# A change to a kernel

A Trainium2 kernel in Tile. Each change is traced through the code before it is run; then its result is given, and at the end why.

## The inputs

From the reference program:

~~~python
D_MODEL = 1024
BATCH = 1
SEQ = 512
DEPTH = 2
HEAD_DIM = 64
ROPE_THETA = 10000.0
NORM_EPS = 1e-6
BLOCK = 128
A_HEADS = 6
IDX_HEADS = 8
IDX_DIM = 64
TOPK_MAX = 256
B_GROUPS = ((128, 1), (512, 4), (2048, 16))
B_HEADS_PER_GROUP = 4
B_HEADS = B_HEADS_PER_GROUP * len(B_GROUPS)
C_HEADS = 8
C_KV_HEADS = 2
C_WINDOW = 128
N_BRANCHES = 3
D_FF = 4 * D_MODEL
IN_WIDTHS = (A_HEADS * HEAD_DIM, HEAD_DIM, HEAD_DIM,
             IDX_HEADS * IDX_DIM, IDX_DIM, IDX_HEADS,
             B_HEADS * HEAD_DIM, B_HEADS * HEAD_DIM, B_HEADS * HEAD_DIM,
             C_HEADS * HEAD_DIM, C_KV_HEADS * HEAD_DIM, C_KV_HEADS * HEAD_DIM,
             N_BRANCHES * D_MODEL)
IN_WIDTH = sum(IN_WIDTHS)
kernel_name = "hybrid_gated_dsa_dilated_sinkswa"
_drawn_inputs = setup_inputs
def setup_inputs(seed: int = 0) -> dict:
    key = jax.random.key(seed)
    ks = jax.random.split(key, 15)
    def normal(k, shape, scale):
        return jax.random.normal(k, shape, jnp.float32) * scale
    def gain(k, shape):
        return 1.0 + 0.05 * jax.random.normal(k, shape, jnp.float32)
    x = normal(ks[0], (BATCH, SEQ, D_MODEL), 1.0)
    positions = jnp.tile(jnp.arange(SEQ, dtype=jnp.int32)[None, :], (BATCH, 1))
    return {
        "x": x,
        "positions": positions,
        "attn_norm": gain(ks[1], (DEPTH, D_MODEL)),
        "w_in": normal(ks[2], (DEPTH, D_MODEL, IN_WIDTH), D_MODEL ** -0.5),
        "idx_k_norm": gain(ks[3], (DEPTH, IDX_DIM)),
        "sinks": normal(ks[4], (DEPTH, C_HEADS), 0.5),
        "w_a": normal(ks[5], (DEPTH, A_HEADS * HEAD_DIM, D_MODEL), (A_HEADS * HEAD_DIM) ** -0.5),
        "w_b": normal(ks[6], (DEPTH, B_HEADS_PER_GROUP * HEAD_DIM, D_MODEL), (B_HEADS_PER_GROUP * HEAD_DIM) ** -0.5),
        "w_c": normal(ks[7], (DEPTH, C_HEADS * HEAD_DIM, D_MODEL), (C_HEADS * HEAD_DIM) ** -0.5),
        "w_o": normal(ks[8], (DEPTH, D_MODEL, D_MODEL), D_MODEL ** -0.5),
        "mlp_norm": gain(ks[9], (DEPTH, D_MODEL)),
        "w_up": normal(ks[10], (DEPTH, D_MODEL, D_FF), D_MODEL ** -0.5),
        "w_down": normal(ks[11], (DEPTH, D_FF, D_MODEL), D_FF ** -0.5),
        "final_norm": gain(ks[12], (D_MODEL,)),
    }
def setup_inputs(seed=0):
    import zlib
    import numpy as np
    out = dict(_drawn_inputs(seed))
    spreads = {}
    factors = {'idx_k_norm': 3.559, 'sinks': 8.0}
    for name, (base, spread) in spreads.items():
        noise = np.random.default_rng([zlib.crc32(name.encode()), seed]).standard_normal(out[name].shape)
        drawn = base * np.exp(spread * noise) if base else spread * noise
        out[name] = __import__('jax').numpy.asarray(drawn.astype(out[name].dtype))
    for name, factor in factors.items():
        out[name] = (out[name] * factor).astype(out[name].dtype)
    return out
~~~

## The kernel

This version passes the check below.

~~~python
import math
from fractions import Fraction
from contextlib import ExitStack
from itertools import chain
import numpy as np
import concourse.bacc as _bacc
import concourse.bass as bass
import concourse.tile as tile
from concourse import mybir
from concourse._compat import with_exitstack
from concourse.bass_utils import run_bass_kernel_spmd
from concourse.masks import make_identity
F32 = mybir.dt.float32
F32R = mybir.dt.float32r
BF16 = mybir.dt.bfloat16
I32 = mybir.dt.int32
AF = mybir.ActivationFunctionType
ALU = mybir.AluOpType
P = 128
T = 512
NT = 4
D = 1024
NK = 8
HD = 64
DEPTH = 2
EPS = 1e-6
NEG = -1.0e30
TAKEN = -3.0e38
TOPK = 128
SC = 0.125
OFF_A, OFF_IQ, OFF_IK = 0, 512, 1024
OFF_BQ, OFF_BK, OFF_BV = 1096, 1864, 2632
OFF_CQ, OFF_CK = 3400, 3912
OFF_G = 4168
def f32(ap):
    return ap.bitcast(F32)
class Trunk:
    def __init__(self, ctx, tc, ins, out, dbg=None):
        self.tc, self.nc, self.ins, self.out = tc, tc.nc, ins, out
        self.dbg = dbg or {}
        pool = lambda n, **kw: ctx.enter_context(tc.tile_pool(name=n, **kw))
        self.cp = pool("cp", bufs=1)
        self.sb = pool("sb", bufs=2)
        self.ps = pool("ps", bufs=2, space=bass.MemoryType.PSUM)
        self.dr = pool("dr", bufs=1, space=bass.MemoryType.DRAM)
        self.n = 0
    def uid(self, s):
        self.n += 1
        return f"{s}_{self.n}"
    BUFS = dict(a=17, raw=2, hi=5, lo=5, t=6, sg=4, pt=3, lg=3, st=24, mb=3)
    def st(self, shape, tag, dt=F32, bufs=None):
        return self.sb.tile(shape, dt, tag=tag, name=self.uid(tag), bufs=bufs or self.BUFS[tag])
    def arena(self, shape, dt=F32R):
        return self.st(shape, "a", dt)
    def psum(self, shape, tag):
        return self.ps.tile(shape, F32, tag=tag, name=self.uid("ps" + tag),
                            bufs=dict(g=3, l=2, t=2, o=1)[tag])
    def dump(self, name, ap):
        if name in self.dbg:
            self.nc.sync.dma_start(self.dbg[name], ap)
    def consts(self):
        nc, cp = self.nc, self.cp
        self.ident = cp.tile([P, P], F32, name="ident")
        make_identity(nc, self.ident)
        w = self.st([P, 4, P], "t")
        nc.gpsimd.memset(w, 0.0)
        le, gt, ge, d16 = (w[:, i, :] for i in range(4))
        tri = lambda o, pat, cm, base: nc.gpsimd.affine_select(
            out=o, in_=o, pattern=[[pat, P]], compare_op=ALU.is_ge, fill=NEG,
            base=base, channel_multiplier=cm)
        tri(le, -1, 1, 0)
        tri(gt, 1, -1, -1)
        tri(ge, 1, -1, 0)
        it = self.st([P, P], "t", I32)
        nc.gpsimd.iota(it, pattern=[[-1, P]], base=P, channel_multiplier=1)
        nc.vector.tensor_scalar(it, it, 3, None, op0=ALU.bitwise_and)
        nc.vector.tensor_copy(d16, it)
        nc.vector.tensor_scalar(d16, d16, 0.5, NEG, op0=ALU.is_gt, op1=ALU.mult)
        tri(d16, -1, 1, 0)
        self.m_le = cp.tile([P, P], BF16, name="m_le")
        nc.vector.tensor_copy(self.m_le, le)
        self.m_c = cp.tile([P, 2, P], BF16, name="m_c")
        self.m_b0 = cp.tile([P, 2, P], BF16, name="m_b0")
        self.m_b1 = cp.tile([P, 2, P], BF16, name="m_b1")
        for m, x, y in ((self.m_c, gt, le), (self.m_b0, ge, le), (self.m_b1, le, d16)):
            nc.vector.tensor_copy(m[:, 0, :], x)
            nc.vector.tensor_copy(m[:, 1, :], y)
        self.mhalf = cp.tile([P, 1], F32, name="mhalf")
        nc.gpsimd.memset(self.mhalf, -0.5)
        sel = cp.tile([4, 2, P], F32, name="sel")
        nc.gpsimd.memset(sel, 1.0)
        for pr in range(2):
            s2 = sel[:, pr, :]
            nc.gpsimd.affine_select(out=s2, in_=s2, pattern=[[1, P]], compare_op=ALU.is_ge,
                                    fill=0.0, base=pr * P, channel_multiplier=-64)
            nc.gpsimd.affine_select(out=s2, in_=s2, pattern=[[-1, P]], compare_op=ALU.is_ge,
                                    fill=0.0, base=63 - pr * P, channel_multiplier=64)
        self.sel = cp.tile([4, 2, P], F32R, name="selr")
        nc.vector.tensor_copy(self.sel, sel)
    def rope_tables(self):
        nc, cp = self.nc, self.cp
        pos = cp.tile([P, NT], I32, name="pos")
        nc.sync.dma_start(pos, self.ins["positions"].rearrange("o (b p) -> p (o b)", p=P))
        posf = cp.tile([P, NT], F32, name="posf")
        nc.vector.tensor_copy(posf, pos)
        inv = cp.tile([P, 32], F32, name="inv")
        vals = (10000.0 ** (-np.arange(32) / 32)).astype(np.float32)
        for i in range(32):
            nc.gpsimd.memset(inv[:, i : i + 1], float(vals[i]))
        n = NT * 32
        ft = lambda: self.st([P, n], "t")
        v = nc.vector
        ang = self.arena([P, n], F32)
        for b in range(NT):
            v.tensor_scalar(ang[:, b * 32 : b * 32 + 32], inv, posf[:, b : b + 1], None, op0=ALU.mult)
        whole = self.arena([P, n], I32)
        v.tensor_copy(whole, ang)
        wf = self.arena([P, n], F32)
        v.tensor_copy(wf, whole)
        s3 = self.arena([P, n], F32)
        v.tensor_tensor(s3, ang, wf, op=ALU.subtract)
        v.tensor_scalar(s3, s3, float(np.float32(1 / (2 * math.pi))), None, op0=ALU.mult)
        s1 = self.arena([P, n], F32)
        s2 = self.arena([P, n], F32)
        inv2pi = Fraction(INV_2PI_NUM, 1 << 160)
        for j in range(4):
            c = (inv2pi * (1 << (8 * j))) % 1
            c1 = Fraction(int(c * (1 << 12)), 1 << 12)
            c2 = Fraction(int((c - c1) * (1 << 24)), 1 << 24)
            c3 = c - c1 - c2
            pi = self.st([P, n], "t", I32)
            if j == 0:
                v.tensor_scalar(pi, whole, 255, None, op0=ALU.bitwise_and)
            elif j < 3:
                v.tensor_scalar(pi, whole, 8 * j, 255, op0=ALU.arith_shift_right, op1=ALU.bitwise_and)
            else:
                v.tensor_scalar(pi, whole, 24, None, op0=ALU.arith_shift_right)
            pf = ft()
            v.tensor_copy(pf, pi)
            if j == 0:
                v.tensor_scalar(s1, pf, float(c1), None, op0=ALU.mult)
                v.tensor_scalar(s2, pf, float(c2), None, op0=ALU.mult)
            else:
                v.scalar_tensor_tensor(s1, pf, float(c1), s1, op0=ALU.mult, op1=ALU.add)
                v.scalar_tensor_tensor(s2, pf, float(c2), s2, op0=ALU.mult, op1=ALU.add)
            v.scalar_tensor_tensor(s3, pf, float(c3), s3, op0=ALU.mult, op1=ALU.add)
        def frac(x):
            xi = self.st([P, n], "t", I32)
            v.tensor_copy(xi, x)
            xf = ft()
            v.tensor_copy(xf, xi)
            v.tensor_tensor(x, x, xf, op=ALU.subtract)
        def wrap(x):
            g = ft()
            v.tensor_scalar(g, x, 0.5, None, op0=ALU.is_gt)
            v.tensor_tensor(x, x, g, op=ALU.subtract)
            g = ft()
            v.tensor_scalar(g, x, -0.5, None, op0=ALU.is_lt)
            v.tensor_tensor(x, x, g, op=ALU.add)
        frac(s1)
        wrap(s1)
        v.tensor_tensor(s2, s2, s3, op=ALU.add)
        v.tensor_tensor(s1, s1, s2, op=ALU.add)
        wrap(s1)
        self.cos = cp.tile([P, NT, 64], F32, name="cos")
        self.sin = cp.tile([P, NT, 64], F32, name="sin")
        two_pi = float(np.nextafter(np.float32(2 * math.pi), np.float32(0)))
        s1v = s1.rearrange("p (b d) -> p b d", d=32)
        nc.scalar.activation(self.sin[:, :, 32:64], s1v, AF.Sin, scale=two_pi)
        nc.vector.tensor_scalar(self.sin[:, :, 0:32], self.sin[:, :, 32:64], -1.0, None, op0=ALU.mult)
        v.tensor_scalar(s1, s1, 0.25, None, op0=ALU.add)
        wrap(s1)
        for h in range(2):
            nc.scalar.activation(self.cos[:, :, h * 32 : h * 32 + 32], s1v, AF.Sin, scale=two_pi)
    def norm(self, h, gb):
        nc = self.nc
        ss = self.st([P, 1], "st")
        junk = self.arena([P, D], F32)
        nc.scalar.activation(junk, h, AF.Square, accum_out=ss)
        ms = self.st([P, 1], "st")
        nc.vector.tensor_scalar(ms, ss, 1.0 / D, EPS, op0=ALU.mult, op1=ALU.add)
        rs = self.st([P, 1], "st")
        nc.gpsimd.tensor_tensor(rs, ms, self.mhalf, op=ALU.pow)
        u = junk
        nc.vector.scalar_tensor_tensor(u, h, rs, gb, op0=ALU.mult, op1=ALU.mult)
        return u
    def gain(self, ap):
        gb = self.arena([P, D], F32)
        self.nc.sync.dma_start(gb, ap.partition_broadcast(P))
        return gb
    def norm_T(self, h, gb, tb, uT):
        nc = self.nc
        u = self.norm(h, gb)
        for half in range(2):
            ps = self.psum([P, 4, P], "t")
            for i in range(4):
                k = half * 4 + i
                nc.tensor.transpose(ps[:, i, :], u[:, k * P : (k + 1) * P], self.ident)
            hi = uT["hi"][:, half * 4 : half * 4 + 4, tb * P : (tb + 1) * P]
            lo = uT["lo"][:, half * 4 : half * 4 + 4, tb * P : (tb + 1) * P]
            nc.scalar.copy(hi, ps)
            nc.vector.tensor_tensor(lo, ps, f32(hi), op=ALU.subtract)
    def load(self, parts, width):
        nc = self.nc
        raw = self.st([P, 1024], "raw")
        for dst, src in parts:
            nc.sync.dma_start(dst(raw), src)
        hi = self.st([P, 1024], "hi", F32R)
        lo = self.st([P, 1024], "lo", F32R)
        nc.scalar.copy(hi[:, :width], raw[:, :width])
        nc.vector.tensor_tensor(lo[:, :width], raw[:, :width], f32(hi[:, :width]), op=ALU.subtract)
        return hi, lo
    def load_chunk(self, w, k0, nk, cols):
        n = sum(c for _, c in cols)
        out = []
        for k in range(k0, k0 + nk, 2):
            parts = []
            off = 0
            for c0, c in cols:
                def dst(raw, off=off, c=c):
                    return raw[:, : 2 * n].rearrange("p (k n) -> p k n", k=2)[:, :, off : off + c]
                parts.append((dst, w[k * P : (k + 2) * P, c0 : c0 + c].rearrange("(k p) n -> p k n", p=P)))
                off += c
            hi, lo = self.load(parts, 2 * n)
            for i in range(2):
                out.append((hi[:, i * n : (i + 1) * n], lo[:, i * n : (i + 1) * n]))
        return out
    def mm3(self, out, lhs, rhs, start, stop):
        nc = self.nc
        (lh, ll), (rh, rl) = lhs, rhs
        nc.tensor.matmul(out, lh, rh, start=start, stop=False)
        nc.tensor.matmul(out, lh, rl, start=False, stop=False)
        nc.tensor.matmul(out, ll, rh, start=False, stop=stop)
    def gemm_tok(self, uT, w, cols, tbs, evac):
        n = sum(c for _, c in cols)
        wk = self.load_chunk(w, 0, NK, cols)
        for tb in tbs:
            ps = self.psum([P, T], "g")
            for k in range(NK):
                lhs = tuple(uT[x][:, k, tb * P : (tb + 1) * P] for x in ("hi", "lo"))
                self.mm3(ps[:, :n], lhs, wk[k], k == 0, k == NK - 1)
            evac(tb, ps)
            yield
    def rope(self, src, tb, nh, dup=1):
        nc = self.nc
        x = src.rearrange("p (h two d) -> p h two d", two=2, d=32)
        c = self.cos[:, tb : tb + 1, :].to_broadcast([P, nh, 64])
        s = self.sin[:, tb : tb + 1, :].rearrange("p o (two d) -> p o two d", two=2).to_broadcast([P, nh, 2, 32])
        t1 = self.st([P, T], "t")
        t2 = self.st([P, T], "t")
        v1 = t1[:, : nh * 64].rearrange("p (h d) -> p h d", d=64)
        v2 = t2[:, : nh * 64].rearrange("p (h two d) -> p h two d", two=2, d=32)
        nc.vector.tensor_tensor(v1, src.rearrange("p (h d) -> p h d", d=64), c, op=ALU.mult)
        nc.vector.tensor_tensor(v2, x[:, :, ::-1, :], s, op=ALU.mult)
        v2 = t2[:, : nh * 64].rearrange("p (h d) -> p h d", d=64)
        if dup == 1:
            nc.vector.tensor_tensor(v1, v1, v2, op=ALU.add)
            return t1
        o = self.st([P, T], "t")
        ov = o[:, : nh * dup * 64].rearrange("p (h e d) -> p h e d", e=dup, d=64)
        nc.vector.tensor_tensor(
            ov, v1.unsqueeze(2).to_broadcast([P, nh, dup, 64]),
            v2.unsqueeze(2).to_broadcast([P, nh, dup, 64]), op=ALU.add)
        return o
    def transposes(self, src, n):
        ps = self.psum([P, 4, P], "t")
        for i in range(n):
            self.nc.tensor.transpose(ps[:, i, :], src[:, i * P : (i + 1) * P], self.ident)
        return ps
    def stack_q(self, roped, nh):
        nc = self.nc
        q = self.arena([P, 8, P])[:, :nh, :]
        np_ = nh // 2
        ps = self.transposes(roped, np_)
        for e in range(2):
            src = ps[e * 64 : e * 64 + 64, :np_, :]
            hi = q[0:64, e::2, :]
            nc.scalar.copy(hi, src)
            nc.vector.tensor_tensor(q[64:128, e::2, :], src, f32(hi), op=ALU.subtract)
        return q
    def dup_k(self, roped, n, tb, dst):
        nc = self.nc
        ps = self.transposes(roped, n)
        for i in range(n):
            hi = dst[i][:, 0, tb * P : (tb + 1) * P]
            nc.scalar.copy(hi, ps[:, i, :])
            nc.vector.tensor_tensor(dst[i][:, 1, tb * P : (tb + 1) * P], ps[:, i, :], f32(hi), op=ALU.subtract)
    def stack_v(self, src, dst):
        nc = self.nc
        nc.scalar.copy(dst[:, 0:64], src)
        nc.vector.tensor_tensor(dst[:, 64:128], src, f32(dst[:, 0:64]), op=ALU.subtract)
    def qk(self, out, q, k, c0, n):
        nc = self.nc
        nc.tensor.matmul(out, q, k[:, 0, c0 : c0 + n], start=True, stop=False)
        nc.tensor.matmul(out, q, k[:, 1, c0 : c0 + n], start=False, stop=True)
    def softmax(self, ps_list, masks, n, init=None, sink=None, normalize=True):
        nc = self.nc
        nh = len(ps_list)
        lg = self.st([P, 1024], "lg")
        nm = self.st([P, 4], "st")
        den = self.st([P, 4], "st")
        for i, ps in enumerate(ps_list):
            li = lg[:, i * n : (i + 1) * n]
            nc.vector.tensor_tensor_reduce(
                out=li, in0=ps, in1=masks[i], scale=-SC, scalar=init[i] if init else 3.0e38,
                op0=ALU.add, op1=ALU.min, accum_out=nm[:, i : i + 1])
        for i in range(nh):
            li = lg[:, i * n : (i + 1) * n]
            nc.scalar.activation(li, li, AF.Exp, bias=nm[:, i : i + 1], scale=-1.0, accum_out=den[:, i : i + 1])
        if sink is not None:
            es = self.st([P, 4], "st")
            nc.vector.tensor_tensor(es[:, :nh], sink, nm[:, :nh], op=ALU.add)
            nc.scalar.activation(es[:, :nh], es[:, :nh], AF.Exp)
            nc.vector.tensor_tensor(den[:, :nh], den[:, :nh], es[:, :nh], op=ALU.add)
        if normalize:
            rd = self.st([P, 4], "st")
            nc.vector.reciprocal(rd[:, :nh], den[:, :nh])
            for i in range(nh):
                li = lg[:, i * n : (i + 1) * n]
                nc.vector.tensor_scalar(li, li, rd[:, i : i + 1], None, op0=ALU.mult)
        return lg, nm, den
    def split_pt(self, ps, n):
        nc = self.nc
        pt = self.st([P, 2, T], "pt", F32R)
        nc.scalar.copy(pt[:, 0, :n], ps)
        nc.vector.tensor_tensor(pt[:, 1, :n], ps, f32(pt[:, 0, :n]), op=ALU.subtract)
        return pt
    def av_shared(self, pts, vs, n):
        nc = self.nc
        ps = self.psum([P, T], "o")
        for i, (pt, v) in enumerate(zip(pts, vs)):
            nc.tensor.matmul(ps[:, :n], v, pt[:, 0, :n], start=i == 0, stop=False)
            nc.tensor.matmul(ps[:, :n], v, pt[:, 1, :n], start=False, stop=i == len(pts) - 1)
        return ps
    def put_o(self, ps, heads, qb, oT):
        nc = self.nc
        n = len(heads) * P
        t = self.st([P, T], "t")
        nc.scalar.copy(t[0:64, :n], ps[64:128, :n])
        for i, hd in enumerate(heads):
            o = oT(hd // 2)[(hd % 2) * 64 : (hd % 2) * 64 + 64, qb * P : (qb + 1) * P]
            nc.vector.tensor_tensor(o, ps[0:64, i * P : (i + 1) * P], t[0:64, i * P : (i + 1) * P], op=ALU.add)
    def idx_project(self, uT, w):
        self.iq = {}
        def ev(tb, ps):
            self.iq[tb] = self.stack_q(self.rope(ps, tb, 8), 8)
        yield from self.gemm_tok(uT, w, [(OFF_IQ, 512)], range(1, NT), ev)
    def small_project(self, uT, w, l):
        nc = self.nc
        self.ikd = self.arena([P, 2, T])
        self.ckd = [self.arena([P, 2, T]) for _ in range(2)]
        self.cv = self.arena([P, NT, 2, P])
        self.iw = {}
        def ev(tb, ps):
            sq = self.st([P, 64], "st64", bufs=4)
            ss = self.st([P, 1], "st")
            nc.scalar.activation(sq, ps[:, 0:64], AF.Square, accum_out=ss)
            ms = self.st([P, 1], "st")
            nc.vector.tensor_scalar(ms, ss, 1.0 / HD, EPS, op0=ALU.mult, op1=ALU.add)
            rs = self.st([P, 1], "st")
            nc.gpsimd.tensor_tensor(rs, ms, self.mhalf, op=ALU.pow)
            ikn = self.st([P, 64], "st64", bufs=4)
            nc.vector.scalar_tensor_tensor(ikn, ps[:, 0:64], rs, self.ikg[l], op0=ALU.mult, op1=ALU.mult)
            iw = self.st([P, 8], "iw", bufs=8)
            nc.vector.tensor_scalar(iw, ps[:, 64:72], float(np.float32(8 ** -0.5)), None, op0=ALU.mult)
            self.iw[tb] = iw
            self.dup_k(self.rope(ikn, tb, 1, dup=2), 1, tb, [self.ikd])
            self.dup_k(self.rope(ps[:, 72:200], tb, 2, dup=2), 2, tb, self.ckd)
            for g in range(2):
                self.stack_v(ps[:, 200 + 64 * g : 264 + 64 * g], self.cv[:, tb, g, :])
        yield from self.gemm_tok(uT, w, [(OFF_IK, 72), (OFF_CK, 256)], range(NT), ev)
    def idx_score(self):
        nc = self.nc
        self.score = {}
        a2, a1 = self.arena([P, D], F32), self.arena([P, D], F32)
        accs = {3: a2[:, 0:T], 2: a1[:, 0:T], 1: a2[:, T:D]}
        for qb in (3, 2, 1):
            n = (qb + 1) * P
            acc = accs[qb]
            for h in range(8):
                ps = self.psum([P, T], "l")
                self.qk(ps[:, :n], self.iq[qb][:, h, :], self.ikd, 0, n)
                rel = self.st([P, T], "t")
                nc.scalar.activation(rel[:, :n], ps[:, :n], AF.Relu, scale=SC)
                wcol = self.iw[qb][:, h : h + 1]
                if h == 0:
                    nc.vector.tensor_scalar(acc[:, :n], rel[:, :n], wcol, None, op0=ALU.mult)
                else:
                    nc.vector.scalar_tensor_tensor(acc[:, :n], rel[:, :n], wcol, acc[:, :n], op0=ALU.mult, op1=ALU.add)
                yield
            dg = acc[:, qb * P : n]
            nc.vector.tensor_tensor(dg, dg, self.m_le, op=ALU.add)
            self.score[qb] = acc
            self.dump(f"score{qb}", acc)
            yield
    def topk(self):
        nc = self.nc
        self.mask_a = {0: self.m_le}
        for qb in (1, 2, 3):
            n = (qb + 1) * P
            acc = self.score[qb]
            for r in range(TOPK // 8):
                m8 = self.st([P, 8], "m8", bufs=4)
                nc.vector.max(out=m8, in_=acc[:, :n])
                nc.vector.match_replace(out=acc[:, :n], in_to_replace=m8, in_values=acc[:, :n], imm_value=TAKEN)
                yield
            mb = self.st([P, T], "mb", BF16)
            nc.vector.tensor_scalar(mb[:, :n], acc[:, :n], -2.0e38, NEG, op0=ALU.is_gt, op1=ALU.mult)
            self.mask_a[qb] = mb
            yield
    def a_project(self, uT, w):
        self.aq = {}
        self.akd = self.arena([P, 2, T])
        self.av = self.arena([P, NT, P])
        def ev(tb, ps):
            self.stack_v(ps[:, 448:512], self.av[:, tb, :])
            r = self.rope(ps[:, :448], tb, 7)
            self.aq[tb] = self.stack_q(r, 6)
            k2 = self.st([P, T], "t")
            self.nc.vector.tensor_copy(
                k2[:, :P].rearrange("p (e d) -> p e d", e=2),
                r[:, 384:448].unsqueeze(1).to_broadcast([P, 2, 64]))
            self.dup_k(k2, 1, tb, [self.akd])
        yield from self.gemm_tok(uT, w, [(OFF_A, 512)], range(NT), ev)
    def a_attend(self):
        nc = self.nc
        self.oA = [self.arena([P, 2, T], F32), self.arena([P, 2, T], F32)]
        oT = lambda p: self.oA[p // 2][:, p % 2, :]
        for qb in range(NT):
            n = (qb + 1) * P
            for h0 in (0, 3):
                lgs = []
                for hs in ((h0, h0 + 1), (h0 + 2,)):
                    pss = []
                    for h in hs:
                        ps = self.psum([P, T], "l")
                        self.qk(ps[:, :n], self.aq[qb][:, h, :], self.akd, 0, n)
                        pss.append(ps[:, :n])
                    lg, _, _ = self.softmax(pss, [self.mask_a[qb][:, :n]] * len(hs), n)
                    lgs += [lg[:, i * n : (i + 1) * n] for i in range(len(hs))]
                    yield
                pts = []
                for sb in range(qb + 1):
                    ps = self.psum([P, 4, P], "t")
                    for i in range(3):
                        nc.tensor.transpose(ps[:, i, :], lgs[i][:, sb * P : (sb + 1) * P], self.ident)
                    pts.append(self.split_pt(ps.rearrange("p h q -> p (h q)")[:, : 3 * P], 3 * P))
                    yield
                ps = self.av_shared(pts, [self.av[:, sb, :] for sb in range(qb + 1)], 3 * P)
                self.put_o(ps, [h0, h0 + 1, h0 + 2], qb, oT)
                yield
    def c_project(self, uT, w):
        self.cq = {}
        def ev(tb, ps):
            self.cq[tb] = self.stack_q(self.rope(ps, tb, 8), 8)
        yield from self.gemm_tok(uT, w, [(OFF_CQ, 512)], range(NT), ev)
    def c_attend(self, l):
        nc = self.nc
        self.oC = [self.arena([P, 2, T], F32), self.arena([P, 2, T], F32)]
        oT = lambda p: self.oC[p // 2][:, p % 2, :]
        for qb in range(NT):
            b0 = max(qb - 1, 0)
            nb = qb - b0 + 1
            n = nb * P
            mask = self.m_c.rearrange("p b c -> p (b c)")[:, 2 * P - n :]
            for g in range(2):
                pss = []
                for i in range(4):
                    if i % 2 == 0:
                        ps = self.psum([P, T], "l")
                    o = ps[:, (i % 2) * 256 : (i % 2) * 256 + n]
                    self.qk(o, self.cq[qb][:, 4 * g + i, :], self.ckd[g], b0 * P, n)
                    pss.append(o)
                lg, _, _ = self.softmax(
                    pss, [mask] * 4, n,
                    init=[self.nsink[l][:, 4 * g + i : 4 * g + i + 1] for i in range(4)],
                    sink=self.sink[l][:, 4 * g : 4 * g + 4])
                yield
                pts = []
                for sb in range(nb):
                    ps = self.psum([P, 4, P], "t")
                    for i in range(4):
                        nc.tensor.transpose(ps[:, i, :], lg[:, i * n + sb * P : i * n + (sb + 1) * P], self.ident)
                    pts.append(self.split_pt(ps.rearrange("p h q -> p (h q)"), T))
                    yield
                ps = self.av_shared(pts, [self.cv[:, b0 + sb, g, :] for sb in range(nb)], T)
                self.put_o(ps, [4 * g + i for i in range(4)], qb, oT)
                yield
    def b_alloc(self):
        self.stat_n = self.st([P, 2, NT, 4], "bst", bufs=6)
        self.stat_c = self.st([P, 2, NT, 4], "bst", bufs=6)
    def b_project(self, uT, w, pr):
        nc = self.nc
        res = {}
        for which, off in (("q", OFF_BQ), ("k", OFF_BK), ("v", OFF_BV)):
            cols = [(off + g * 256 + pr * P, P) for g in range(3)]
            if which != "v":
                dst = [self.arena([P, 2, T]) for _ in range(3)]
                res[which] = dst
                def ev(tb, ps, dst=dst):
                    r = self.rope(ps[:, :384], tb, 6)
                    pt = self.transposes(r, 3)
                    s = slice(tb * P, (tb + 1) * P)
                    nc.scalar.copy(dst[0][:, 0, s], pt[:, 0, :])
                    nc.vector.tensor_tensor(dst[0][:, 1, s], pt[:, 0, :], f32(dst[0][:, 0, s]), op=ALU.subtract)
                    for g in (1, 2):
                        src = pt[:, g, :].rearrange("p (j r) -> p r j", r=4)
                        hi, lo = (dst[g][:, x, :].rearrange("p (r j) -> p r j", r=4)[:, :, tb * 32 : tb * 32 + 32]
                                  for x in (0, 1))
                        nc.scalar.copy(hi, src)
                        nc.vector.tensor_tensor(lo, src, f32(hi), op=ALU.subtract)
            else:
                v0 = self.arena([P, 2, NT, P])
                raw = self.arena([P, NT, 256], F32)
                res["v0"] = v0
                def ev(tb, ps, v0=v0, raw=raw):
                    nc.scalar.copy(v0[:, 0, tb, :], ps[:, 0:P])
                    nc.vector.tensor_tensor(v0[:, 1, tb, :], ps[:, 0:P], f32(v0[:, 0, tb, :]), op=ALU.subtract)
                    t = self.st([P, T], "t")
                    nc.scalar.copy(t[:, :256], ps[:, P:384])
                    nc.sync.dma_start(raw[tb * 32 : tb * 32 + 32, :, :], t[:, :256])
            yield from self.gemm_tok(uT, w, cols, range(NT), ev)
        vh = self.arena([P, NT, 256])
        vl = self.arena([P, NT, 256])
        nc.scalar.copy(vh, raw)
        nc.vector.tensor_tensor(vl, raw, f32(vh), op=ALU.subtract)
        res["v1"] = (vh, vl)
        self.b[pr] = res
        yield
    def b_attend(self, pr):
        nc = self.nc
        r = self.b[pr]
        ob = self.arena([P, 2, T], F32)
        o0, o1 = ob[:, 0, :], ob[:, 1, :]
        self.ob[pr] = (o0, o1)
        for e in range(2):
            j = 2 * pr + e
            ep = slice(e * 64, e * 64 + 64)
            q = lambda g, s: tuple(r["q"][g][ep, x, s] for x in (0, 1))
            k = lambda g, s: tuple(r["k"][g][ep, x, s] for x in (0, 1))
            for kind in range(2):
                po = self.psum([P, T], "o")
                for b2 in range(2):
                    pss, masks, nbs = [], [], []
                    ps = self.psum([P, T], "l")
                    for i in range(2):
                        b = 2 * b2 + i
                        s = slice(b * P, (b + 1) * P)
                        if kind == 0:
                            b0 = max(b - 1, 0)
                            n = (b - b0 + 1) * P
                            o = ps[:, i * 256 : i * 256 + n]
                            self.mm3(o, q(0, s), k(0, slice(b0 * P, (b + 1) * P)), True, True)
                            m = self.m_b0
                        else:
                            n = 256
                            o = ps[:, i * 256 : i * 256 + n]
                            for g in (1, 2):
                                self.mm3(o[:, (g - 1) * P : g * P], q(g, s), k(g, s), True, True)
                            m = self.m_b1
                        pss.append(o)
                        masks.append(m.rearrange("p b c -> p (b c)")[:, 256 - n :])
                        nbs.append(n // P)
                    st = self.stat_n if kind == 0 else self.stat_c
                    lg = self.st([P, 1024], "lg")
                    for i in range(2):
                        b = 2 * b2 + i
                        li = lg[:, i * 256 : i * 256 + nbs[i] * P]
                        nc.vector.tensor_tensor_reduce(
                            out=li, in0=pss[i], in1=masks[i], scale=-SC, scalar=3.0e38,
                            op0=ALU.add, op1=ALU.min, accum_out=st[:, 0, b, j : j + 1])
                    for i in range(2):
                        b = 2 * b2 + i
                        li = lg[:, i * 256 : i * 256 + nbs[i] * P]
                        nc.scalar.activation(li, li, AF.Exp, bias=st[:, 0, b, j : j + 1], scale=-1.0,
                                             accum_out=st[:, 1, b, j : j + 1])
                    yield
                    pt = self.psum([P, 4, P], "t")
                    c = 0
                    where = []
                    for i in range(2):
                        for x in range(nbs[i]):
                            nc.tensor.transpose(pt[:, c, :], lg[:, i * 256 + x * P : i * 256 + (x + 1) * P], self.ident)
                            where.append((i, x, c))
                            c += 1
                    pp = self.split_pt(pt.rearrange("p h q -> p (h q)")[:, : c * P], c * P)
                    yield
                    for i, x, c in where:
                        b = 2 * b2 + i
                        s = slice(b * P, (b + 1) * P)
                        if kind == 0:
                            kb = b - nbs[i] + 1 + x
                            v = tuple(r["v0"][:, y, kb, e * 64 : e * 64 + 64] for y in (0, 1))
                        else:
                            v = tuple(vv[:, b, x * P + e * 64 : x * P + e * 64 + 64] for vv in r["v1"])
                        rhs = tuple(pp[:, y, c * P : (c + 1) * P] for y in (0, 1))
                        self.mm3(po[0:64, s], v, rhs, x == 0, x == nbs[i] - 1)
                    yield
                nc.scalar.copy((o0, o1)[kind][ep, :], po[0:64, :])
                yield
    def b_merge(self):
        nc = self.nc
        v = nc.vector
        cn = self.st([P, 2, NT, 4], "bst", bufs=6)
        for b in range(NT):
            src = self.stat_c[b * 32 : b * 32 + 32, :, :, :].rearrange("p s r j -> p r s j")
            t = self.st([32, NT, 2, 4], "bt", bufs=4)
            v.tensor_copy(t, src)
            nc.sync.dma_start(cn[:, :, b, :], t)
        nm0, d0 = self.stat_n[:, 0], self.stat_n[:, 1]
        nm1, d1 = cn[:, 0], cn[:, 1]
        s16 = lambda: self.st([P, NT, 4], "s16", bufs=12)
        nM = s16()
        v.tensor_tensor(nM, nm0, nm1, op=ALU.min)
        es = []
        for nm in (nm0, nm1):
            e = s16()
            v.tensor_tensor(e, nM, nm, op=ALU.subtract)
            nc.scalar.activation(e, e, AF.Exp)
            es.append(e)
        a, b_ = s16(), s16()
        v.tensor_tensor(a, es[0], d0, op=ALU.mult)
        v.tensor_tensor(b_, es[1], d1, op=ALU.mult)
        v.tensor_tensor(a, a, b_, op=ALU.add)
        rd = s16()
        v.reciprocal(rd, a)
        rows = []
        for e in es:
            v.tensor_tensor(e, e, rd, op=ALU.mult)
            ps = self.psum([P, 4, P], "t")
            for b in range(NT):
                nc.tensor.transpose(ps[0:4, b, :], e[:, b, :], self.ident)
            w = self.st([P, 2, T], "pt", F32R)[0:4]
            pf = ps.rearrange("p b q -> p (b q)")[0:4, :]
            nc.scalar.copy(w[:, 0, :], pf)
            v.tensor_tensor(w[:, 1, :], pf, f32(w[:, 0, :]), op=ALU.subtract)
            rows.append(w)
        yield
        self.oB = self.arena([P, 2, T], F32)
        for pr in range(2):
            o0, o1 = self.ob[pr]
            bc = []
            for w in rows:
                ps = self.psum([P, T], "l")
                nc.tensor.matmul(ps, self.sel[:, pr, :], w[:, 0, :], start=True, stop=False)
                nc.tensor.matmul(ps, self.sel[:, pr, :], w[:, 1, :], start=False, stop=True)
                bc.append(ps)
            t = self.st([P, T], "t")
            v.tensor_tensor(t, o0, bc[0], op=ALU.mult)
            t2 = self.st([P, T], "t")
            v.tensor_tensor(t2.rearrange("p (j r) -> p j r", r=4),
                            bc[1].rearrange("p (j r) -> p j r", r=4),
                            o1.rearrange("p (r j) -> p j r", r=4), op=ALU.mult)
            v.tensor_tensor(self.oB[:, pr, :], t, t2, op=ALU.add)
            yield
    def split_o(self):
        nc = self.nc
        self.dump("oA0", self.oA[0]); self.dump("oA1", self.oA[1])
        self.dump("oB", self.oB)
        self.dump("oC0", self.oC[0]); self.dump("oC1", self.oC[1])
        out = []
        for t, n in ((self.oA[0], 2), (self.oA[1], 1), (self.oB, 2), (self.oC[0], 2), (self.oC[1], 2)):
            for i in range(n):
                s = self.arena([P, 2, T])
                nc.scalar.copy(s[:, 0, :], t[:, i, :])
                nc.vector.tensor_tensor(s[:, 1, :], t[:, i, :], f32(s[:, 0, :]), op=ALU.subtract)
                out.append((s[:, 0, :], s[:, 1, :]))
        self.os = (out[0:3], out[3:5], out[5:9])
    def gates(self, uT, w, f, sgs):
        nc = self.nc
        wk = self.load_chunk(w, 0, NK, [(OFF_G + i * D + f * P, P) for i in range(3)])
        for i in range(3):
            ps = self.psum([P, T], "g")
            for k in range(NK):
                lhs = tuple(x[:, i * P : (i + 1) * P] for x in wk[k])
                self.mm3(ps, lhs, (uT["hi"][:, k, :], uT["lo"][:, k, :]), k == 0, k == NK - 1)
            sg = self.st([P, T], "sg")
            nc.scalar.activation(sg, ps, AF.Tanh, scale=0.5)
            d = self.dr.tile([P, T], F32, name=self.uid("sgd"))
            nc.sync.dma_start(d, sg)
            sgs.append(d)
            yield
    def branches(self, l, f, sgs):
        nc = self.nc
        ins = self.ins
        wa, wb, wc = ins["w_a"][l], ins["w_b"][l], ins["w_c"][l]
        fs = slice(f * P, (f + 1) * P)
        kk = lambda w: w[:, fs].rearrange("(k p) n -> p k n", p=P)
        v3 = lambda raw, a, n: raw[:, a * P : (a + n) * P].rearrange("p (k n) -> p k n", n=P)
        h1 = self.load([(lambda r: v3(r, 0, 3), kk(wa)), (lambda r: v3(r, 3, 2), kk(wb))], 5 * P)
        h2 = self.load([(lambda r: v3(r, 0, 4), kk(wc))], 4 * P)
        sgd, sgs = sgs, []
        for d in sgd:
            t = self.st([P, T], "sg")
            nc.sync.dma_start(t, d)
            sgs.append(t)
        for i, (ws, a, os_) in enumerate(((h1, 0, self.os[0]), (h1, 3, self.os[1]), (h2, 0, self.os[2]))):
            ps = self.psum([P, T], "g")
            for k, o in enumerate(os_):
                lhs = tuple(x[:, (a + k) * P : (a + k + 1) * P] for x in ws)
                self.mm3(ps, lhs, o, k == 0, k == len(os_) - 1)
            nc.vector.scalar_tensor_tensor(sgs[i], sgs[i], 1.0, ps, op0=ALU.add, op1=ALU.mult)
            if i:
                nc.vector.tensor_tensor(sgs[0], sgs[0], sgs[i], op=ALU.add)
        m = self.arena([P, 2, T])
        nc.scalar.activation(m[:, 0, :], sgs[0], AF.Copy, scale=0.5)
        nc.vector.scalar_tensor_tensor(m[:, 1, :], sgs[0], 0.5, f32(m[:, 0, :]), op0=ALU.mult, op1=ALU.subtract)
        self.m.append((m[:, 0, :], m[:, 1, :]))
        yield
    def out_project(self, l, done):
        nc = self.nc
        for c in range(2):
            wk = self.load_chunk(self.ins["w_o"][l], 0, NK, [(c * T, T)])
            for tb in range(NT):
                s = slice(tb * P, (tb + 1) * P)
                ps = self.psum([P, T], "g")
                for k in range(NK):
                    self.mm3(ps, tuple(x[:, s] for x in self.m[k]), wk[k], k == 0, k == NK - 1)
                hc = self.h[tb][:, c * T : (c + 1) * T]
                nc.vector.tensor_tensor(hc, hc, ps, op=ALU.add)
                if c == 1:
                    done(tb)
                yield
    def mlp(self, l, uT, done):
        nc = self.nc
        acts = {}
        def up(c):
            wk = self.load_chunk(self.ins["w_up"][l], 0, NK, [(c * T, T)])
            for i in range(4):
                ps = self.psum([P, T], "g")
                for k in range(NK):
                    lhs = tuple(x[:, i * P : (i + 1) * P] for x in wk[k])
                    self.mm3(ps, lhs, (uT["hi"][:, k, :], uT["lo"][:, k, :]), k == 0, k == NK - 1)
                r = self.st([P, T], "t")
                nc.scalar.activation(r, ps, AF.Relu)
                nc.scalar.activation(r, r, AF.Square)
                a = self.arena([P, 2, T])
                nc.scalar.copy(a[:, 0, :], r)
                nc.vector.tensor_tensor(a[:, 1, :], r, f32(a[:, 0, :]), op=ALU.subtract)
                acts[c * 4 + i] = (a[:, 0, :], a[:, 1, :])
                yield
        def down(qd):
            for c in range(2):
                wk = self.load_chunk(self.ins["w_down"][l], qd * NK, NK, [(c * T, T)])
                for tb in range(NT):
                    s = slice(tb * P, (tb + 1) * P)
                    ps = self.psum([P, T], "g")
                    for k in range(NK):
                        self.mm3(ps, tuple(x[:, s] for x in acts[qd * NK + k]), wk[k], k == 0, k == NK - 1)
                    hc = self.h[tb][:, c * T : (c + 1) * T]
                    nc.vector.tensor_tensor(hc, hc, ps, op=ALU.add)
                    if c == 1 and qd == 3:
                        done(tb)
                    yield
        for qd in range(4):
            yield from up(2 * qd)
            yield from up(2 * qd + 1)
            yield from down(qd)
    def new_uT(self):
        return {x: self.sb.tile([P, NK, T], F32R, tag="uT" + x, name=self.uid("uT"), bufs=1) for x in ("hi", "lo")}
    def params(self):
        nc, cp = self.nc, self.cp
        self.ikg, self.sink, self.nsink = [], [], []
        for l in range(DEPTH):
            g = cp.tile([P, 64], F32, name=f"ikg{l}")
            nc.sync.dma_start(g, self.ins["idx_k_norm"][l].partition_broadcast(P))
            s = cp.tile([P, 8], F32, name=f"sink{l}")
            nc.sync.dma_start(s, self.ins["sinks"][l].partition_broadcast(P))
            ns = cp.tile([P, 8], F32, name=f"nsink{l}")
            nc.vector.tensor_scalar(ns, s, -1.0, None, op0=ALU.mult)
            self.ikg.append(g)
            self.sink.append(s)
            self.nsink.append(ns)
def run(gen):
    for _ in gen:
        pass
def weave(main, fill, ratio):
    acc = 0.0
    for _ in fill:
        acc += ratio
        while acc >= 1.0:
            acc -= 1.0
            if next(main, StopIteration) is StopIteration:
                acc = -1e9
    run(main)
def spread(main, fill, n_main):
    fl = list(fill) if not hasattr(fill, "__next__") else fill
    for _ in main:
        for _ in range(n_main):
            next(fl, None)
    run(fl)
def build(tr):
    nc, ins = tr.nc, tr.ins
    tr.consts()
    tr.params()
    tr.rope_tables()
    x = ins["x"]
    gb = tr.gain(ins["attn_norm"][0])
    uT = tr.new_uT()
    for tb in range(NT):
        h = tr.arena([P, D], F32)
        nc.sync.dma_start(h, x[0, tb * P : (tb + 1) * P, :])
        tr.norm_T(h, gb, tb, uT)
    hd = [x[0, tb * P : (tb + 1) * P, :] for tb in range(NT)]
    for l in range(DEPTH):
        w = ins["w_in"][l]
        tr.b, tr.ob, tr.m = {}, {}, []
        tr.b_alloc()
        sgs = [[] for _ in range(NK)]
        gt = chain(*[tr.gates(uT, w, f, sgs[f]) for f in range(NK)])
        run(tr.idx_project(uT, w))
        run(tr.small_project(uT, w, l))
        run(tr.idx_score())
        tk = tr.topk()
        spread(tr.c_project(uT, w), tk, 3)
        run(tr.c_attend(l))
        run(tr.a_project(uT, w))
        run(tr.b_project(uT, w, 0))
        run(tr.a_attend())
        run(tr.b_attend(0))
        run(tr.b_project(uT, w, 1))
        run(tr.b_attend(1))
        run(tr.b_merge())
        tr.split_o()
        run(gt)
        for f in range(NK):
            run(tr.branches(l, f, sgs[f]))
        gb = tr.gain(ins["mlp_norm"][l])
        uT = tr.new_uT()
        tr.h = []
        for tb in range(NT):
            h = tr.arena([P, D], F32)
            nc.sync.dma_start(h, hd[tb])
            tr.h.append(h)
        run(tr.out_project(l, lambda tb: tr.norm_T(tr.h[tb], gb, tb, uT)))
        if l + 1 < DEPTH:
            gb2 = tr.gain(ins["attn_norm"][l + 1])
            uT2 = tr.new_uT()
            hd = [tr.dr.tile([P, D], F32, name=f"h_{l}_{tb}") for tb in range(NT)]
            def done(tb):
                tr.norm_T(tr.h[tb], gb2, tb, uT2)
                nc.sync.dma_start(hd[tb], tr.h[tb])
        else:
            gb2 = tr.gain(ins["final_norm"])
            uT2 = None
            def done(tb):
                u = tr.norm(tr.h[tb], gb2)
                nc.sync.dma_start(tr.out[0, tb * P : (tb + 1) * P, :], u)
        run(tr.mlp(l, uT, done))
        uT = uT2
INV_2PI_NUM = 232605209918111709774537830547806037080859518310
@with_exitstack
def tile_trunk(ctx: ExitStack, tc: tile.TileContext, *args, dbg=None):
    ins = dict(zip(_INS, args[:-1]))
    build(Trunk(ctx, tc, ins, args[-1], dbg))
_INS = ["x", "positions", "attn_norm", "w_in", "idx_k_norm", "sinks", "w_a", "w_b", "w_c", "w_o",
        "mlp_norm", "w_up", "w_down", "final_norm"]
_OUT = (1, T, D)
def kernel(**inputs):
    nc = _bacc.Bacc("TRN2", target_bir_lowering=False, num_devices=1)
    arrays, args = {}, []
    for name in _INS:
        a = np.ascontiguousarray(inputs[name])
        arrays[f"in_{name}_dram"] = a
        args.append(nc.dram_tensor(f"in_{name}_dram", a.shape, mybir.dt.from_np(a.dtype), kind="ExternalInput").ap())
    out = nc.dram_tensor("out_0_dram", _OUT, F32, kind="ExternalOutput").ap()
    with tile.TileContext(nc) as tc:
        tile_trunk(tc, *args, out)
    if not nc.is_finalized():
        nc.finalize()
    r = run_bass_kernel_spmd(nc, [arrays], core_ids=[0])
    return r.results[0]["out_0_dram"]
~~~

## The check

Each version is built for the chip and then run in the instruction-level simulator with its race detector on. The run must end, and the outputs must be finite and agree with the reference within bounds. A version can fail by a data race, a semaphore race, a deadlock, NaN or inf, wrong values, a read of memory that it has not written, or a refusal by the build. The simulator fills memory that was never written with NaN and refuses most reads of bytes that still belong to an earlier tile. Tile gives a tile its slot at its first write; tiles of one tag take their slots in the order in which the code first writes them, while other ready work may be reordered; a deadlock over slots is found when the kernel is built.

## Change 1, to the kernel above

~~~diff
--- before.py
+++ after.py
@@ -200,7 +200,7 @@
             lo = uT["lo"][:, half * 4 : half * 4 + 4, tb * P : (tb + 1) * P]
             nc.scalar.copy(hi, ps)
             nc.vector.tensor_tensor(lo, ps, f32(hi), op=ALU.subtract)
-    def load(self, parts, width):
+    def load(self, parts, width, lo_eng=None):
         nc = self.nc
         raw = self.st([P, 1024], "raw")
         for dst, src in parts:
@@ -208,9 +208,9 @@
         hi = self.st([P, 1024], "hi", F32R)
         lo = self.st([P, 1024], "lo", F32R)
         nc.scalar.copy(hi[:, :width], raw[:, :width])
-        nc.vector.tensor_tensor(lo[:, :width], raw[:, :width], f32(hi[:, :width]), op=ALU.subtract)
+        (lo_eng or nc.vector).tensor_tensor(lo[:, :width], raw[:, :width], f32(hi[:, :width]), op=ALU.subtract)
         return hi, lo
-    def load_chunk(self, w, k0, nk, cols):
+    def load_chunk(self, w, k0, nk, cols, lo_eng=None):
         n = sum(c for _, c in cols)
         out = []
         for k in range(k0, k0 + nk, 2):
@@ -221,7 +221,7 @@
                     return raw[:, : 2 * n].rearrange("p (k n) -> p k n", k=2)[:, :, off : off + c]
                 parts.append((dst, w[k * P : (k + 2) * P, c0 : c0 + c].rearrange("(k p) n -> p k n", p=P)))
                 off += c
-            hi, lo = self.load(parts, 2 * n)
+            hi, lo = self.load(parts, 2 * n, lo_eng)
             for i in range(2):
                 out.append((hi[:, i * n : (i + 1) * n], lo[:, i * n : (i + 1) * n]))
         return out
@@ -254,7 +254,7 @@
         nc.vector.tensor_tensor(v2, x[:, :, ::-1, :], s, op=ALU.mult)
         v2 = t2[:, : nh * 64].rearrange("p (h d) -> p h d", d=64)
         if dup == 1:
-            nc.vector.tensor_tensor(v1, v1, v2, op=ALU.add)
+            nc.gpsimd.tensor_tensor(v1, v1, v2, op=ALU.add)
             return t1
         o = self.st([P, T], "t")
         ov = o[:, : nh * dup * 64].rearrange("p (h e d) -> p h e d", e=dup, d=64)
@@ -668,7 +668,7 @@
         self.os = (out[0:3], out[3:5], out[5:9])
     def gates(self, uT, w, f, sgs):
         nc = self.nc
-        wk = self.load_chunk(w, 0, NK, [(OFF_G + i * D + f * P, P) for i in range(3)])
+        wk = self.load_chunk(w, 0, NK, [(OFF_G + i * D + f * P, P) for i in range(3)], nc.gpsimd)
         for i in range(3):
             ps = self.psum([P, T], "g")
             for k in range(NK):
@@ -774,21 +774,10 @@
 def run(gen):
     for _ in gen:
         pass
-def weave(main, fill, ratio):
-    acc = 0.0
-    for _ in fill:
-        acc += ratio
-        while acc >= 1.0:
-            acc -= 1.0
-            if next(main, StopIteration) is StopIteration:
-                acc = -1e9
-    run(main)
-def spread(main, fill, n_main):
-    fl = list(fill) if not hasattr(fill, "__next__") else fill
-    for _ in main:
-        for _ in range(n_main):
-            next(fl, None)
-    run(fl)
+def merge(*streams):
+    order = sorted(((i + 0.5) / n, j) for j, (_, n) in enumerate(streams) for i in range(n))
+    for _, j in order:
+        next(streams[j][0], None)
 def build(tr):
     nc, ins = tr.nc, tr.ins
     tr.consts()
@@ -810,19 +799,19 @@
         gt = chain(*[tr.gates(uT, w, f, sgs[f]) for f in range(NK)])
         run(tr.idx_project(uT, w))
         run(tr.small_project(uT, w, l))
-        run(tr.idx_score())
+        merge((tr.idx_score(), 28), (tr.c_project(uT, w), 5))
         tk = tr.topk()
-        spread(tr.c_project(uT, w), tk, 3)
-        run(tr.c_attend(l))
+        merge((tr.c_attend(l), 31), (gt, 9), (tk, 20))
+        merge((tr.b_project(uT, w, 0), 14), (tk, 10))
+        merge((tr.b_attend(0), 29), (tk, 21), (gt, 6))
+        run(tk)
+        merge((tr.b_project(uT, w, 1), 14))
+        merge((tr.b_attend(1), 29), (gt, 3))
+        run(tr.b_merge())
         run(tr.a_project(uT, w))
-        run(tr.b_project(uT, w, 0))
-        run(tr.a_attend())
-        run(tr.b_attend(0))
-        run(tr.b_project(uT, w, 1))
-        run(tr.b_attend(1))
-        run(tr.b_merge())
+        merge((tr.a_attend(), 45), (gt, 6))
+        run(gt)
         tr.split_o()
-        run(gt)
         for f in range(NK):
             run(tr.branches(l, f, sgs[f]))
         gb = tr.gain(ins["mlp_norm"][l])
~~~

### Trace

**1. The diff in order.**
- `load` and `load_chunk` take `lo_eng`. It selects the engine that writes tag `lo` from `raw` and `hi`.
- `rope`, `dup == 1`: the last add moves to GpSimd (tag `t`).
- `gates` passes `nc.gpsimd`, so only its `lo` tiles move.
- `weave` and `spread` go; `merge` appears and touches no memory itself.
- `build`: new order. `idx_score` is mixed with `c_project`; `c_attend` and `b_attend(0)` with `topk` and `gates`; `b_project(0)` with `topk`; `b_attend(1)` and `a_attend` with `gates`; `a_project` and `a_attend` come after `b_merge`; `split_o` comes after `gt` is drained. Tags touched, among others: `a`, `t`, `hi`, `lo`, `lg`, `pt`, `mb`, `sg`; PSUM `g`, `l`, `t`, `o`.

**2. Operands of the GpSimd subtraction.**
The call is `tensor_tensor(lo[:, :width], raw[:, :width], f32(hi[:, :width]), op=ALU.subtract)`. `raw`, `hi` and `lo` come from `self.sb`, so all three are in SBUF. The Trainium skill's GPSIMD page bars only PSUM, and none is present. For gates, n = 3·128 = 384 and width = 768 ≤ 1024; all 768 columns of `raw` are filled by three DMAs of 2×128. `hi` is written by ScalarE first. Could the float32r output be refused or left unrounded? The output tile keeps the declared type F32R, as it had under VectorE. The Trainium skill does not say how GpSimd rounds float32r. This stays a small residue; `lo` is a correction term, so a slight rounding difference would matter little.

**3. Operands of the `rope` add.**
`v1` is a view of `t1` and `v2` a view of `t2`, both SBUF F32. The PSUM `src` is read only by the two VectorE multiplications before it. The sum is in place with identical views, `[P, nh, 64]`, and each Q7 core works on its own 16 partitions, so no cross-core read arises. The producers are VectorE and the consumers are PE transposes (and VectorE in `a_project`, for `k2`). No `tile_critical` surrounds them, so the generated semaphores order them. The `dup=2` path keeps VectorE.

**4. Generator counts.**
- `idx_score`: 3·(8+1) = 27 yields; 28 calls end it.
- `c_project`: 4 yields; 5 calls.
- `c_attend`: qb 0 gives 2·(1+1+1) = 6, the other three 2·4 = 8 each; 30 yields, 31 calls.
- `topk`: 3·(16+1) = 51 yields; 20+10+21 = 51 calls, then `run(tk)`.
- `b_project`: 12+1 = 13 yields; 14 calls.
- `b_attend`: 2·2·(2·3+1) = 28 yields; 29 calls.
- `a_attend`: `for h0` twice per qb, each 2+(qb+1)+1: 2·(4+5+6+7) = 44 yields; 45 calls.
- `gt`: 8·3 = 24 yields; 9+6+3+6 = 24 calls, then `run(gt)`.

No main stream is cut short. `merge` sorts midpoints, and each stream keeps its own order.

**5. Names read before written?**
`topk` reads `self.score[qb]` only after `idx_score` has ended. `c_project`'s `cq` is complete before `c_attend` starts. `self.b[pr] = res` is set before the 13th yield, before `b_attend(pr)`. `b_merge` needs `ob[0]` and `ob[1]`, `stat_n` and `stat_c`; all are written by the two `b_attend` calls. `a_attend` reads `mask_a[qb]` after `run(tk)`. `split_o` reads `oA`, `oB`, `oC`, all complete. `branches` needs three entries in each `sgs[f]`; `run(gt)` precedes it. In `a_attend` the `aq`, `akd` and `av` tiles come from `a_project` directly above. All are closed.

**6. Tag `a`, 17 slots: can the new order overfill it?**
Live tiles in code order:
- `idx_project` iq 3; `small_project` adds ikd, two ckd and cv: 7.
- First merge: a2 and a1, cq 4: 13. Afterwards iq and ikd are dead: 9.
- `c_attend` adds oC 2: 11. Afterwards a2, a1 and oC remain: 4.
- `b_project(0)`: q 3, k 3, v0, raw, vh, vl: 14; raw then dies: 13. ob: 14.
- After `b_attend(0)` and `run(tk)`: oC 2 and ob: 3.
- `b_project(1)`: 13, then 12; ob: 13; then 4.
- `b_merge`: oB gives 5, then 3.
- `a_project`: aq 4, akd, av: 9; oA 2: 11; then 5.
- `split_o`: 5+9 = 14 at most, then 9.
- `branches`: 9+7 m = 16 at most, one below the limit. The ninth `os` tile is still needed at f = 7, but the m tile of f = 7 is first written only after the last read of the `os` tiles.
- Then `os` dies, and gb, four h and junk over 8 m give 14. The MLP part is untouched.

First-write order differs from `tile()` order for a1, which is first written at qb = 2, after cq[0]. No release waits on a later tile there, since the count is only 13.

**7. Other tags under interleaving.**
`hi` and `lo` have 5 slots, and one chunk holds 4 across its yields. Do two chunk users overlap? `gt` is mixed only with `c_attend`, `b_attend` and `a_attend`, none of which calls `load_chunk`. The stops at 9, 15, 18 and 24 calls are multiples of 3, so no gate chunk is half used when `b_project(1)` or `a_project` starts loading. That closes the most likely deadlock.

`lg`, `pt` and PSUM `o` are held across yields by one attend at a time; `topk` and `gates` take none of them. `a_attend` at qb = 3 collects four `pt` tiles on 3 slots: the fourth waits on the first tile's two matmuls, which need only that tile and bank `o`. The gate matmuls inserted between use `g` and do not wait on `pt`, so no cycle is added. `sg` is written, sent to DRAM and freed. `mb` holds 3, and the layer-1 masks come after layer 0's `a_attend`. `t` has 6 slots, and `rope`, `rel` and `put_o` finish with theirs inside a step.

**8. PSUM and `uT`.**
Gates use `g` (3 banks), attention `l` and `t`: different tiles, different banks. Groups never stay open across a yield within one bank; in `po` the column blocks each close with `x == nbs[i] - 1` before the next starts. `uT` has `bufs=1`; its successor is first written in `out_project`, after every gate and `a_project` have read it.

**9. Space, accumulators, tables.**
No new tag or larger tile appears, so space does not grow. Tanh now falls among Exp calls; the Trainium skill's ScalarE page puts tanh in the exp set, and any load needed is placed in the build anyway.

**10. Weighing.**
No fault has been found. The riskiest new access is the GpSimd write of F32R `lo` in `gates`, closed by `lo = self.st([P, 1024], "lo", F32R)`, an SBUF tile of the declared type. The tightest resource is tag `a` at 16 of 17, reached as before in `branches`. The forecast is a pass, with a small remainder for a build rule on GpSimd and float32r.

Verdict before the run: it passes the check (chance of passing: 90 in 100).

### Result

The version passed the check.

## Why change 1 passed

A near version deadlocked:

~~~text
DeadlockException: Deadlock detected!
Tile hi_428_1934 (needed by I-1936, InstTensorCopy from kernel.py::210) is waiting for a slot of tag 'hi' of pool 'sb' (bufs=5); all of that tag's slots are held by hi_386_1755, hi_389_1763, hi_392_1771, hi_395_1779, hi_425_1926.
Tile raw_433_1946 (needed by I-1947, InstDMACopy from kernel.py::207) is waiting for a slot of tag 'raw' of pool 'sb' (bufs=2); all of that tag's slots are held by raw_427_1930, raw_430_1938.
Tile psg_451_2082 (needed by I-2083, InstMatmult from kernel.py::231) is waiting for a slot of tag 'g' of pool 'ps' (bufs=3); all of that tag's slots are held by psg_436_1954, psg_441_1996, psg_446_2039.
[cut]
~~~

From that version to this one:

~~~diff
--- before.py
+++ after.py
@@ -802,10 +802,10 @@
         merge((tr.idx_score(), 28), (tr.c_project(uT, w), 5))
         tk = tr.topk()
-        merge((tr.c_attend(l), 31), (gt, 8), (tk, 16))
-        merge((tr.b_project(uT, w, 0), 14), (tk, 12), (gt, 2))
-        merge((tr.b_attend(0), 29), (tk, 23), (gt, 4))
+        merge((tr.c_attend(l), 31), (gt, 9), (tk, 20))
+        merge((tr.b_project(uT, w, 0), 14), (tk, 10))
+        merge((tr.b_attend(0), 29), (tk, 21), (gt, 6))
         run(tk)
         merge((tr.b_project(uT, w, 1), 14))
-        merge((tr.b_attend(1), 29), (gt, 4))
+        merge((tr.b_attend(1), 29), (gt, 3))
         run(tr.b_merge())
         run(tr.a_project(uT, w))
~~~

The easiest break was the five `hi`/`lo` slots. `gates` loads four tiles of each at its first `next` and reads them over three. A gate chunk left half used leaves one slot of each to any `load_chunk` that follows, until the gate's last group has run.

This version stops `gt` at 9, 15, 18 and 24 calls, all multiples of three, through `(gt, 9)`, `(gt, 6)`, `(gt, 3)`, `(gt, 6)`. `merge((tr.b_project(uT, w, 0), 14), (tk, 10))` has no gates in it.

The near version stopped at 8, with gate 2's third matmul group pending. Four `hi` slots stayed held, likely `hi_386_1755` to `hi_395_1779`. `b_project` got one, `hi_425_1926`, and `hi_428_1934` waited.

The pending gate came too late. Its first call sorts at 0.5/2 = 0.25, tied with `b_project`'s fourth call at 3.5/14, and stream 0 goes first. So its `g` tile stands behind four projection tiles. Three (`psg_436_1954`, `psg_441_1996`, `psg_446_2039`) hold every `g` slot, likely waiting for the missing weights, and `psg_451_2082` waits. The gate cannot run, so its `hi` tiles are never released.

The deciding rule is the stated one that tiles of a tag take slots in code order of first write; the message shows the full tags.

The trace in hindsight. The forecast was right. Step 7 decided it: "The stops at 9, 15, 18 and 24 calls are multiples of 3". Recounted, 9, 9+6, 9+6+3 and 9+6+3+6 agree, and `gt` is merged only with attends and `topk` (which step 7 leaves out of its list), none of which loads a chunk. The near version's stops, 8, 10, 14 and 18, confirm the mechanism. The result settles that the build accepts the GpSimd write of F32R `lo`, left open in step 2, and that its values stay within bounds in the simulator; rounding on the chip is not run. It also settles that tag `a` at 17 suffices.

To carry over. When a generator that holds a loaded chunk across yields is woven among others by call counts, check that its running count is a multiple of its calls per chunk wherever another user of the same limited tag starts loading.
